# A change to a kernel

A Trainium2 kernel in raw Bass. Each change is traced through the code before it is run; then its result is given, and at the end why.

## The inputs

From the reference program:

~~~python
D_MODEL = 1024
BATCH = 1
SEQ = 256
DEPTH = 1
DEC_BATCH = 8
DEC_SEQ = 8
PAST_LEN = 1024
PAGE_SIZE = 128
HEAD_DIM = 64
N_FOX_HEADS = 8
N_MOBA_HEADS = 8
FOX_WIDTH = N_FOX_HEADS * HEAD_DIM
MOBA_WIDTH = N_MOBA_HEADS * HEAD_DIM
IN_WIDTH = 3 * FOX_WIDTH + N_FOX_HEADS + 3 * MOBA_WIDTH
FOX_QBLOCK = 128
MOBA_BLOCK = 256
MOBA_TOPK = 3
MOBA_QCHUNK = 16
T5_BUCKETS = 32
T5_MAX_DIST = 128
N_GROUPS = 4
EXPERTS_PER_GROUP = 8
N_EXPERTS = N_GROUPS * EXPERTS_PER_GROUP
TOPK_IN_GROUP = 2
D_EXPERT = D_MODEL // 4
MOE_ROW_BLOCK = 128
RMS_EPS = 1e-6
kernel_name = 'hymba_fox_moba_hmoe_decode_step'
~~~

The reference program's inputs, by name, type and shape:

~~~text
x_prompt: float32 [1, 256, 1024]
x_sample: float32 [8, 8, 1024]
cache_fox_k: float32 [1, 80, 128, 8, 64]
cache_fox_v: float32 [1, 80, 128, 8, 64]
cache_fox_logf: float32 [1, 80, 128, 8]
cache_moba_k: float32 [1, 80, 128, 8, 64]
cache_moba_v: float32 [1, 80, 128, 8, 64]
page_table: int32 [8, 8]
c_prompt: float32 [1, 1024]
c_sample: float32 [8, 1024]
w_ada: float32 [1, 1024, 6144]
b_ada: float32 [1, 6144]
g_attn: float32 [1, 1024]
w_in: float32 [1, 1024, 3080]
b_forget: float32 [1, 8]
g_out_fox: float32 [1, 512]
g_out_moba: float32 [1, 512]
t5_bias: float32 [32, 8]
w_out: float32 [1, 1024, 1024]
g_ffn: float32 [1, 1024]
w_router_group: float32 [1, 1024, 4]
b_router_group: float32 [1, 4]
w_router_expert: float32 [1, 1024, 32]
b_router_expert: float32 [1, 32]
w1: float32 [1, 32, 1024, 256]
w3: float32 [1, 32, 1024, 256]
w2: float32 [1, 32, 256, 1024]
g_final: float32 [1024]
~~~

## The kernel

This version passes the check below. Parts that the changes do not touch are left out, as marked.

~~~python
from contextlib import ExitStack
import numpy as np
import concourse.bass as bass
from concourse import mybir
F32 = mybir.dt.float32
I32 = mybir.dt.int32
U32 = mybir.dt.uint32
ALU = mybir.AluOpType
ACT = mybir.ActivationFunctionType
AX = mybir.AxisListType
P = 128
D = 1024
KC = D // P
NP = 256
NB = 8
# ... lines 16 to 25 left out
NSEQ = NB + 1
# ... lines 27 to 37 left out
MOD_SHIFT1, MOD_SCALE1, MOD_GATE1, MOD_SHIFT2, MOD_SCALE2, MOD_GATE2 = range(6)
CONST = {}
_at = 0
for _n, _w in [("ident", P), ("ones", P), ("pick", P), ("pick_own", P), ("causal", 2 * P), ("before", P),
# ... lines 42 to 53 left out
def make_constants():
# ... lines 55 to 59 left out
    put("ident", k == m)
# ... lines 61 to 89 left out
def make_sequence_onehot():
    seq = np.concatenate([np.zeros(NP, int), 1 + np.arange(NS) // NQ])
    return (np.arange(NSEQ)[:, None] == seq[None, :]).astype(np.float32)
def trunk_kernel(nc, ins, outs):
# ... lines 94 to 104 left out
    with ExitStack() as ctx:
        def sb(name, shape, dt=F32):
            return ctx.enter_context(nc.sbuf_tensor(name, shape, dt))
# ... lines 108 to 113 left out
        ring = sb("ring", [P, RS * SLOT])
# ... lines 115 to 117 left out
        work = sb("work", [P, 19456])
        early = work[:, 13824:13824 + NEARLY]
        xh = sb("xh", [P, 2 * KC * NT])
# ... lines 121 to 129 left out
        cst = sb("cst", [P, NCONST])
# ... lines 131 to 133 left out
        ident, ones = const("ident"), const("ones")
        modT = sb("modT", [P, 6 * KC, NSEQ])
        parT = sb("parT", [P, 72])
        wfg = sb("wfg", [P, KC, H])
        wr = sb("wr", [P, KC, NG + NE])
        brow = sb("brow", [P, NG + NE])
        bfg = sb("bfg", [H, 1])
        t5 = sb("t5", [BUCKETS, H])
        t5_far = sb("t5_far", [P, H])
        rstd = sb("rstd", [P, NT])
        lfT = sb("lfT", [H, NT])
        lft = sb("lft", [P, 3, H])
        tables = sb("tables", [P, NB * PAGES], I32)
        table = tables[0:1, :]
        page_no = sb("page_no", [P, 1], I32)
        v_row = sb("v_row", [P, 2 * NB], I32)
        def region(a, n):
            return work[:, a:a + n]
# ... lines 152 to 155 left out
        kt = [region(at, 4096).rearrange("p (c n) -> p c n", c=PC) for at in (10240, 1024)]
# ... lines 157 to 160 left out
        moba_tab = region(14336, H * NP).rearrange("p (h t) -> p h t", h=H)
        p_nat = region(14336, D + NS)
        p_turn = region(15424, D).rearrange("p (q t m) -> p q t m", q=2, t=4)
        p_own = work[0:NS, 16448:16448 + P]
        o_nat = region(16576, 2 * P)
        pick_b = [region(16832 + 256 * i, P) for i in range(2)]
        pick_own_b = [work[0:NS, 16960 + 256 * i:16960 + 256 * i + P] for i in range(2)]
        fox_tab0 = region(16384, H * P).rearrange("p (h t) -> p h t", h=H)
        logf_raw = region(16384, 512)
        logf_tb = region(16896, 512)
        logf_pages = region(5120, PAGE * H)
        logf_turned = region(5120 + PAGE * H, PAGE * H)
        suffix = region(17408, 512)
        near = work[64:, 17920:17920 + P + NQ]
# ... lines 175 to 181 stand in the diff
        par_row = work[0:72, 8832:8832 + P]
        dist_oh = work[0:BUCKETS, 3 * D:3 * D + REV + FWD]
        sq1 = region(0, KC * NT).rearrange("p (k t) -> p k t", k=KC)
        sq = region(14336, KC * NT).rearrange("p (k t) -> p k t", k=KC)
        h_sort = region(0, KC * SORTED).rearrange("p (k t) -> p k t", k=KC)
        h_tok = region(5632, 3 * D).rearrange("p (t d) -> p t d", t=3)
        h_rows = region(5632, ASSIGN // P * D).rearrange("p (j d) -> p j d", j=ASSIGN // P)
        x_tok2 = region(11264, 3 * D).rearrange("p (t d) -> p t d", t=3)
        y_st = region(14336, D).rearrange("p (a n) -> p a n", a=2)
        h_cur = region(16384, 2 * KC * BLK).rearrange("p (a k t) -> p a k t", a=2, k=KC)
        g_tok = xh[:, 0:3 * D].rearrange("p (t d) -> p t d", t=3)
        g2_row = work[0:NSEQ, 17408:17408 + D]
        seq_oh = work[0:NSEQ, 18432:18432 + NT]
        gfin = region(9728, D)
        y_a = region(0, 3 * D).rearrange("p (t d) -> p t d", t=3)
        y_b3 = [region(3072, D), region(4096, D), region(17408, D)]
        small = sb("small", [P, 640])
        c_sig = small[:, 480:480 + KC * NSEQ]
        silu_cT = small[:, 560:560 + KC * NSEQ].rearrange("p (k s) -> p k s", k=KC)
        p_half = sb("p_half", [P, 224])
        stat = p_half[:, 128:]
        gate4, tie4, gate_bias = stat[:, 0:4], stat[:, 4:8], stat[:, 8:12]
        max5, pen5, bias5, sum5 = [stat[:, 12 + 5 * i:17 + 5 * i] for i in range(4)]
        low1, drop1, top1, inv1 = [stat[:, 32 + i:33 + i] for i in range(4)]
        tab_sum = stat[:, 36:40]
        lg = small[:, 0:108].rearrange("p (t n) -> p t n", t=3)
        rt = sb("rt", [P, 254])
        pr_m = rt[:, 0:8].rearrange("p (a n) -> p a n", a=4)
        pr_l = rt[:, 8:16].rearrange("p (a n) -> p a n", a=4)
        pr_p = [(pr_s[:, 0, 0:P], pr_s[:, 0, P:]), (pr_s[:, 1, 0:P], pr_s[:, 1, P:]),
                (small[:, 256:256 + P], small[:, 256 + P:640]), (p_half[:, 0:P], rstd[:, 0:2 * P])]
        g8 = rt[:, 0:24].rearrange("p (t n) -> p t n", t=3)
        gm8 = rt[:, 24:48].rearrange("p (t n) -> p t n", t=3)
        e8 = rt[:, 48:72].rearrange("p (t n) -> p t n", t=3)
        em8 = rt[:, 72:96].rearrange("p (t n) -> p t n", t=3)
        gidf = rt[:, 96:120].rearrange("p (t n) -> p t n", t=3)
# ... lines 218 to 227 left out
        gi8 = sb("gi8", [P, 3, 8], U32)
        ei8 = sb("ei8", [P, 3, 8], U32)
        posu = sb("posu", [P, 6], U32)
        y_row = sb("y_row", [P, NE], U32)
        slotu = sb("slotu", [P, 6], U32)
        sel_e = small[:, 108:204].rearrange("p (t n) -> p t n", t=3)
        A = region(16064, 192).rearrange("p (a t n) -> p a t n", a=2, t=3)
        Asum = small[:, 204:300].rearrange("p (t n) -> p t n", t=3)
        rank = small[:, 300:396].rearrange("p (t n) -> p t n", t=3)
        tmp3 = small[:, 396:492].rearrange("p (t n) -> p t n", t=3)
        place_m = small[:, 492:588].rearrange("p (t n) -> p t n", t=3)
# ... lines 239 to 249 left out
        sq_early = [region(17408, NP), region(17408 + NP, NP), small[:, 0:NP], small[:, NP:2 * NP]]
        root_load = small[:, 639:640]
# ... lines 252 to 257 left out
        start_i = sb("start_i", [1, NE], I32)
        ov_i = sb("ov_i", [1, 2 * MAXOV], I32)
        nov_i = sb("nov_i", [1, 1], I32)
        assert MAXOV == 9
        ps = [ctx.enter_context(nc.psum_tensor(f"ps{i}", [P, 512], F32)) for i in range(8)]
# ... lines 263 to 272 left out
        names = """fin_x fin_scaled v_row pool_set page_in c_exp ada_half ada_row mod_tp head_tp head_ev x_tp
            x_ev_a x_ev_v sq_done ssq_done var_done sqrt_done mod_ev h_done fg_mm fg_v fg_a proj_mm proj_a
            proj_v ktok_tp ktok_ev out_fox out_moba lf_tp lf_ev f_ready f_dma t5_mm t5_ev w_dma tab_dma
            near_in tab_mm tab_rows logf_in logf_pre suf_mm suf_done pr_smm pr_max pr_exp pr_norm pr_tp
            pr_pt pr_pv pr_out o_init q_zero q_set kt_tp kt_a kt_v pick_set cb_mm cb_done s_mm bias_set
# ... lines 278 to 282 left out
        S = {n: sem(n) for n in names}
# ... lines 284 to 288 left out
            return (e, 1) if e <= ES else ((e - ES - 1) % ES, (e - ES - 1) // ES + 2)
        def place_in_turn(turn, k):
            return (k + 1) % ES, turn + 2 + (k + 1) // ES
        PROJ = ([(True, 2, j * P, j) for j in range(8)]
                + [(False, 3, 0, (0, t)) for t in range(3)] + [(True, 3, W + j * P, 8 + j) for j in range(4)]
                + [(True, 4, j * P, 12 + j) for j in range(4)] + [(False, 4, W, (1, t)) for t in range(3)])
        def proj_evac(r):
            transposed, _, _, d = PROJ[r]
            if transposed:
                return qkT[:, d, :], ps[r % 4][:, 0:NT], HD ** -0.5 if d // 4 % 2 == 0 else 1.0
            g, t = d
            n = TILES[t][1]
            return v_tok[0:n, g, t, :], ps[r % 4][0:n, :], 1.0
        def tok_evac(r):
# ... lines 303 to 308 stand in the diff
        WIN_SLOT = {2: 0, 3: 1, 4: 2}
        WIN_IN = {2: 1, 3: 4, 4: 2}
        def key_evac(p, j):
            g, c, q = j // 8, j % 8 // 2, j % 2
            return (kt[g][:, c, 512 * q:512 * q + 512].rearrange("p (a t x) -> p t a x", a=2, t=4),
                    ps[4 + j % 4][:, :].rearrange("p (t a x) -> p t a x", a=2, t=4))
        OUT_ROUNDS = ([(m, 0, NP) for m in range(4)] + [(m, 0, NT) for m in range(4, KC)]
                      + [(m, NP, NT) for m in range(4)])
        OUT_BANK = [4, 5, 6, 7, 2, 3, 4, 5, 6, 7, 2, 3]
        KEY_BANK = [5, 5, 5, 6, 4, 6]
        @block.sync
        def _(sp):
            sp.dma_start(c_row[0:1, :], c_prompt).then_inc(c_in, 16)
            sp.dma_start(c_row[1:NSEQ, :], c_sample).then_inc(c_in, 16)
# ... lines 323 to 513 left out
        def _(act):
            act.dma_start(x_tok[:, 0:2, :], x_prompt[0].rearrange("(t p) d -> p t d", p=P)).then_inc(x_in, 16)
            act.dma_start(x_tok[0:NS, 2, :], x_sample.rearrange("b i d -> (b i) d")).then_inc(x_in, 16)
            at = 0
            for v, n in ((b_ada, 48), (g_attn, 8), (g_ffn, 8), (g_out_fox, 4), (g_out_moba, 4)):
                act.dma_start(par_row[at:at + n, :], v[0].rearrange("(a p) -> a p", p=P)).then_inc(par_in, 16)
                at += n
            act.wait_ge(S["head_tp"], 1)
            nc.scalar.activation(c_sig, ps[4][:, 0:KC * NSEQ], ACT.Exp, scale=-1.0).then_inc(S["c_exp"], 1)
            for k in range(0, KC, 2):
                act.wait_ge(S["x_tp"], k + 1)
                nc.scalar.copy(xT[:, k, :], ps[k % 4][:, 0:NT]).then_inc(S["x_ev_a"], 1)
            for k in range(KC):
                act.wait_ge(*((S["x_ev_a"], k // 2 + 1) if k % 2 == 0 else (S["x_ev_v"], k // 2 + 1)))
                if k == 0:
                    act.wait_ge(S["head_ev"], 2)
# ... lines 530 to 538 stand in the diff
            ada_evac(0)
            ada_evac(1)
            def proj_round(r):
                act.wait_ge(S["proj_mm"], r + 1)
                dst, src, scale = proj_evac(r)
                nc.scalar.activation(dst, src, ACT.Copy, scale=scale).then_inc(S["proj_a"], 1)
            def value_rows_out(g):
                vp, vs, done = ((o_fv_p, o_fv_s, S["out_fox"]), (o_mv_p, o_mv_s, S["out_moba"]))[g]
                vpv = vp[0, 0].rearrange("(t p) h d -> p t (h d)", p=P)
                for t in range(2):
                    act.dma_start(vpv[:, t, :], v_tok[:, g, t, :]).then_inc(done, 16)
                act.dma_start(vs[0].rearrange("b i h d -> (b i) (h d)"), v_tok[0:NS, g, 2, :]).then_inc(done, 16)
            def key_rows_out(g):
                kp, ks_, done = ((o_fk_p, o_fk_s, S["out_fox"]), (o_mk_p, o_mk_s, S["out_moba"]))[g]
# ... lines 553 to 558 left out
            def set_queries(g):
                act.wait_ge(S["q_zero"], g + 1)
                for r in range(2):
                    rows = slice(64 * r, 64 * r + 64)
                    at = 16 * g + 8 * r
                    last = nc.scalar.copy(q_blk[rows, g, :, :, at:at + 8],
# ... lines 565 to 576 left out
            act.wait_ge(S["logf_pre"], 1)
            proj_round(8)
            ada_evac(2)
            proj_round(10)
            act.wait_ge(S["proj_v"], 5)
            act.wait_ge(S["proj_a"], 6)
            value_rows_out(0)
            act.wait_ge(S["f_dma"], 16)
            act.dma_start(fox_tab, scr_f.partition_broadcast(P)).then_inc(S["tab_dma"], 16)
            act.wait_ge(S["lf_ev"], 1)
            act.dma_start(o_fl_p[0, 0].rearrange("(t p) h -> p t h", p=P), lft[:, 0:2, :]).then_inc(S["out_fox"], 16)
            act.dma_start(o_fl_s[0].rearrange("b i h -> (b i) h"), lft[0:NS, 2, :]).then_inc(S["out_fox"], 16)
            proj_round(12)
            key_rows_out(0)
# ... lines 591 to 600 stand in the diff
            value_rows_out(1)
            key_rows_out(1)
            def prompt_turned(n):
                act.wait_ge(S["pr_tp"], n + 1)
                if n >= 2:
                    act.wait_ge(S["pr_pv"], n // 2)
                nc.scalar.copy(pr_pt[:, n % 2, :], ps[4 + n % 2][:, 0:384]).then_inc(S["pr_pt"], 1)
            def prompt_exp(n):
                act.wait_ge(S["pr_max"], 3 * (n + 1))
                for j in range(2):
                    nc.scalar.activation(pr_p[n % 4][j], pr_p[n % 4][j], ACT.Exp,
                                         bias=pr_m[:, n % 4, j:j + 1], accum_out=pr_l[:, n % 4, j:j + 1]
                                         ).then_inc(S["pr_exp"], 1)
            for p in range(9):
# ... lines 615 to 620 stand in the diff
                if p == 5:
                    set_queries(1)
                    nc.scalar.copy(k_own[:, 0:PC, :], qkT[:, PC:2 * PC, NP:])
                    nc.scalar.copy(k_own[:, PC:, :], qkT[:, 3 * PC:4 * PC, NP:]).then_inc(S["q_set"], 1)
            def pick(p):
                nc.scalar.activation(pick_b[p % 2], const("pick"), ACT.Copy, scale=const("of_seq")[:, p:p + 1])
                nc.scalar.activation(pick_own_b[p % 2], const("pick_own", NS), ACT.Copy,
                                     scale=const("of_seq_own", NS)[:, p:p + 1]).then_inc(S["pick_set"], 1)
            def turned_keys(p, j0, j1):
                for j in range(j0, j1, 2):
                    act.wait_ge(S["kt_tp"], 16 * p + j + 1)
                    dst, src = key_evac(p, j)
                    nc.scalar.copy(dst, src).then_inc(S["kt_a"], 1)
            def pair_exp(p):
                act.wait_ge(S["bias_set"], p + 1)
                for n in range(4):
                    q, a = n // 2, n % 2
                    nc.scalar.activation(
                        p_nat[:, 512 * q:512 * q + 512].rearrange("p (t a x) -> p a t x", a=2, t=4)[:, a],
                        ps[q][:, 256 * a:256 * a + 256].rearrange("p (t x) -> p t x", t=4), ACT.Exp,
                        bias=bias5[:, n:n + 1], accum_out=sum5[:, n:n + 1])
                nc.scalar.activation(p_nat[:, D:], ps[2][:, 0:NS], ACT.Exp, bias=bias5[:, 4:5],
                                     accum_out=sum5[:, 4:5]).then_inc(S["p_exp"], 1)
            def pair_turned(p):
                for q in range(2):
                    act.wait_ge(S["p_tp"], 3 * p + q + 1)
                    nc.scalar.copy(p_turn[:, q], ps[6 + q][:, :].rearrange("p (t m) -> p t m", t=4)
                                   ).then_inc(S["p_ev"], 1)
                act.wait_ge(S["p_tp"], 3 * p + 3)
# ... lines 650 to 655 stand in the diff
                    nc.scalar.activation(sq_early[j], oT[:, g * PC + j, 0:NP], ACT.Square).then_inc(S["osq"], 1)
            def prompt_roots():
                for g in range(2):
                    act.wait_ge(S["var_done"], 2 + g)
                    nc.scalar.activation(mr_p[g], mr_p[g], ACT.Sqrt).then_inc(S["sqrt_done"], 1)
            pick(0)
            turned_keys(0, 0, 16)
            pick(1)
            turned_keys(1, 0, 8)
            pair_exp(0)
            turned_keys(1, 8, 16)
            for p in range(NB):
                if 0 < p < NB - 1:
                    turned_keys(p + 1, 0, 16)
# ... lines 670 to 695 left out
            for k in range(KC):
                act.wait_ge(S["h2_normed"], k + 1)
                a, b = [modT[:, m * KC + k, 0:1] for m in (MOD_SCALE2, MOD_SHIFT2)]
                nc.scalar.activation(hT[:, k, 0:NP], hT[:, k, 0:NP], ACT.Identity, scale=a, bias=b
                                     ).then_inc(S["h2_prompt"], 1)
            for r in range(12):
                act.wait_ge(S["htok_tp"], r + 1)
                dst, src = tok_evac(r)
                nc.scalar.copy(dst, src).then_inc(S["htok_ev"], 1)
# ... lines 705 to 709 left out
            for hf in range(2):
                nc.scalar.copy(g2_row[:, 512 * hf:512 * hf + 512], ps[6 + hf][0:NSEQ, :]).then_inc(S["g2_ev"], 1)
            def gate_rows(r):
                act.wait_ge(S["gt_mm"], r + 1)
                t, hf = r // 2, r % 2
                n = TILES[t][1]
                nc.scalar.copy(g_tok[0:n, t, 512 * hf:512 * hf + 512], ps[4 + r % 2][0:n, :]).then_inc(S["gt_ev"], 1)
            for r in range(6):
                gate_rows(r)
            for j in range(ASSIGN // P):
                act.wait_ge(S["sort_tp"], 2 * j + 1)
                nc.scalar.copy(h_sort[:, 0:4, j * P:(j + 1) * P],
# ... lines 722 to 728 left out
            def block_turned(e, par):
                act.wait_ge(S["hid_tp"], e + 1)
                nc.scalar.copy(hid_t[:, par, :, :], ps[6][:, 0:P].rearrange("p (f t) -> p f t", f=FC)
                               ).then_inc(S["hid_t"], 1)
            def block_y_act(par, before, k, used):
# ... lines 734 to 736 left out
                nc.scalar.copy(y_st[0:BLK, par, :], ps[2 + par][0:BLK, :]).then_inc(S["y_ev_a"], 1)
            def store_overflow(i):
                act.wait_ge(S["y_ev_a"], i + NE + 1)
                act.wait_ge(S["y_ev_v"], i + NE + 1)
                for hf in range(2):
                    act.dma_start(scr_y[bass.ds(i * BLK + ASSIGN, BLK), 512 * hf:512 * hf + 512],
                                  y_st[BLK * hf:BLK * hf + BLK, 0, :]).then_inc(S["y_dma0"], 16)
# ... lines 744 to 762 left out
            with act.If(nov > 0):
                with act.Fori(0, nov) as i:
# ... lines 765 to 768 left out
                    nc.scalar.copy(y_st[0:BLK, 0, :], ps[2][0:BLK, :]).then_inc(S["y_ev_a"], 1)
# ... lines 770 to 797 left out
        def _(v):
# ... lines 799 to 809 left out
            tt(silu_cT, ps[4][:, 0:KC * NSEQ].rearrange("p (k s) -> p k s", k=KC),
# ... lines 811 to 821 left out
                rms[0] += 1
                v.wait_ge(S["sqrt_done"], rms[0])
                link(nc.vector.reciprocal(dst, dst))
            def normed(dst, src):
                return tt(dst, src, rstd[:].unsqueeze(1).broadcast_to([P, KC, NT]), ALU.mult)
            def modulate_sample(x, m_scale, m_shift):
                sv = x[:, :, NP:].rearrange("p k (b i) -> p k b i", b=NB)
                a = modT[:, m_scale * KC:(m_scale + 1) * KC, :]
                s = modT[:, m_shift * KC:(m_shift + 1) * KC, :]
                link(tt(sv, sv, a[:, :, 1:].unsqueeze(3).broadcast_to([P, KC, NB, NQ]), ALU.mult))
                return tt(sv, sv, s[:, :, 1:].unsqueeze(3).broadcast_to([P, KC, NB, NQ]), ALU.add)
            v.wait_ge(S["ssq_done"], 1)
            inv_rms(rstd[:], ps[5][:, 0:NT], D)
            v.wait_ge(S["x_ev_a"], 4)
# ... lines 836 to 843 stand in the diff
                a = modT[:, m * KC:(m + 1) * KC, :]
                link(stt(a, a, 1.0, parT[:, at:at + KC].unsqueeze(2).broadcast_to([P, KC, NSEQ]), ALU.add, ALU.mult))
            for m in range(2):
                mod_add(m)
            v.wait_ge(S["mod_ev"], 2)
            mod_gain(MOD_SCALE1, 48)
            modulate_sample(hT, MOD_SCALE1, MOD_SHIFT1)
            for k in range(KC):
                a, b = [modT[:, m * KC + k, 0:1] for m in (MOD_SCALE1, MOD_SHIFT1)]
                ts(hT[:, k, 0:NP], hT[:, k, 0:NP], a, b, ALU.mult, ALU.add).then_inc(S["h_done"], 1)
            v.wait_ge(cst_in, 16)
            v.wait_ge(table_in, 16)
            for a in range(4):
                rows = slice(32 * a, 32 * a + 32)
                ts(v_row[rows, :], tables[rows, :].rearrange("p (g a) -> p g a", a=4)[:, :, a], float(PAGE // 4),
                   const("lane")[rows, :], ALU.mult, ALU.add).then_inc(S["v_row"], 1)
            def proj_round(r):
                v.wait_ge(S["proj_mm"], r + 1)
                dst, src, scale = proj_evac(r)
                ts(dst, src, scale, None, ALU.mult).then_inc(S["proj_v"], 1)
# ... lines 864 to 895 left out
            tv = small[:, 0:128].rearrange("p (c h) -> p c h", c=16)
# ... lines 897 to 900 left out
            link(nc.vector.memset(small[:, 128:256], 0.0))
            link(tt(tv, uv[:, :, 0, :], lv[:, :, 0, :], ALU.add))
            nc.vector.tensor_copy(small[:, 128:256].rearrange("p (b q h) -> p b q h", b=NB, q=2)[:, :, 0],
# ... lines 904 to 912 left out
            mod_add(2)
# ... lines 914 to 917 left out
            nc.vector.tensor_copy(lft[0:NS, 2, :], ps[4][0:NS, 256 + 2 * H:256 + 3 * H]).then_inc(S["lf_ev"], 1)
            key_rows(2)
            proj_round(13)
            v.wait_ge(S["suf_mm"], 1)
            for q in range(2):
                last = nc.vector.tensor_copy(
                    suffix[:, 256 * q:256 * q + 256].rearrange("p (t b h) -> p b t h", t=4, b=NB),
                    ps[5][:, :].rearrange("p (b q t h) -> p q b t h", b=NB, q=2, t=4)[:, q])
            last.then_inc(S["suf_done"], 1)
            mod_add(3)
            proj_round(15)
            v.wait_ge(S["tab_dma"], 16)
            link(tt(fox_tab0, const("causal")[:, P:].unsqueeze(1).broadcast_to([P, H, P]), fox_tab[:, :, 0:P],
# ... lines 931 to 939 stand in the diff
            nc.vector.tensor_copy(tab[64:, 768:D].rearrange("p (t a x) -> p a t x", t=4, a=2)[:, 1],
                                  near[:, 0:P].rearrange("p (x t) -> p t x", t=4))
            nc.vector.tensor_copy(tab[64:, D:].rearrange("p (b j) -> p b j", b=NB),
                                  near[:, P:].unsqueeze(1).broadcast_to([64, NB, NQ]))
            v.wait_ge(S["tab_mm"], 1)
            for q in range(2):
                nc.vector.tensor_copy(tab[0:64, 512 * q:512 * q + 512].rearrange("p (a t x) -> p t a x", a=2, t=4),
                                      ps[5 + 2 * q][0:64, :].rearrange("p (t a x) -> p t a x", a=2, t=4)
                                      ).then_inc(S["tab_rows"], 1)
# ... lines 949 to 955 stand in the diff
            v.wait_ge(S["w_dma"], 16 * 5)
            def prompt_max(n):
                tab = (fox_tab, moba_tab)[n // H][:, n % H, :]
                tab0 = fox_tab0[:, n, :] if n < H else tab[:, P:]
                v.wait_ge(S["pr_smm"], n // 2 + 1)
                if n >= 4:
                    v.wait_ge(S["pr_tp"], n - 3)
                bank = ps[2 * (n // 2 % 2) + n % 2]
                for j, (a, b, bias) in enumerate(((0, P, tab0), (P, 3 * P, tab))):
                    nc.vector.tensor_tensor_reduce(pr_p[n % 4][j], bank[:, a:b], bias, 1.0, NEG,
                                                   ALU.add, ALU.max, pr_m[:, n % 4, j:j + 1]
                                                   ).then_inc(S["pr_max"], 1)
                v.wait_ge(S["pr_max"], 3 * n + 2)
# ... lines 969 to 974 left out
            def prompt_out(p):
                v.wait_ge(S["pr_pv"], p + 1)
                nc.vector.tensor_copy(oT[:, p, 0:NP], ps[6 + p % 2][:, 0:NP]).then_inc(S["pr_out"], 1)
# ... lines 978 to 988 left out
            v.wait_ge(S["tab_rows"], 3)
            nc.vector.tensor_reduce(tab_sum, tab[:, 0:D].rearrange("p (n x) -> p n x", n=4), AX.X, ALU.add
                                    ).then_inc(S["tab_rows"], 1)
# ... lines 992 to 1019 left out
                if p:
                    v.wait_ge(S["o_set"], p)
                link(nc.vector.reduce_sum(inv1, sum5, AX.X))
                link(nc.vector.reciprocal(inv1, inv1))
            def pair_scaled(p):
                v.wait_ge(S["v_done"], p + 1)
                if p:
                    v.wait_ge(S["o_tp"], p)
                ts(o_nat, ps[3][:, 0:2 * P], inv1, None, ALU.mult).then_inc(S["o_set"], 1)
            def pair_output(p):
                v.wait_ge(S["o_tp"], p + 1)
                o = ps[3][:, 2 * P:].rearrange("p (e c g r i) -> p e c g r i", e=2, c=PC, g=2, r=2)
                for g in range(2):
                    for r in range(2):
# ... lines 1034 to 1039 stand in the diff
                if p + 1 < NB:
                    turned_keys(p + 1)
                pair_sums(p)
                if p:
                    pair_output(p - 1)
                if p == 3:
                    for g in range(2):
                        v.wait_ge(S["sqrt_done"], 2 + g)
                        link(nc.vector.reciprocal(mr_p[g], mr_p[g]))
                if p == 4:
                    for k in range(KC):
                        stt(oT[:, k, 0:NP], oT[:, k, 0:NP], parT[:, 64 + k:65 + k], mr_p[k // PC], ALU.mult, ALU.mult
                            ).then_inc(S["on_done"], 1)
                if p + 1 < NB:
# ... lines 1054 to 1071 left out
            def out_round(r):
                m, t0, t1 = OUT_ROUNDS[r]
                v.wait_ge(S["wo_mm"], r + 1)
                bank = ps[OUT_BANK[r]]
                if t1 == NT:
                    link(tt(so.rearrange("p (b i) -> p b i", b=NB),
                            bank[:, NP - t0:NT - t0].rearrange("p (b i) -> p b i", b=NB),
                            gate[:, m, 1:].unsqueeze(2).broadcast_to([P, NB, NQ]), ALU.mult))
                    last = tt(xT[:, m, NP:], xT[:, m, NP:], so, ALU.add)
                if t0 == 0:
                    if t1 == NT:
                        link(last)
                    last = stt(xT[:, m, 0:NP], bank[:, 0:NP], gate[:, m, 0:1], xT[:, m, 0:NP], ALU.mult, ALU.add)
# ... lines 1085 to 1106 left out
            modulate_sample(hT, MOD_SCALE2, MOD_SHIFT2).then_inc(S["h2_normed"], 1)
# ... lines 1108 to 1254 left out
        def _(pe):
            mm, tp = nc.tensor.matmul, nc.tensor.transpose
            pe.wait_ge(cst_in, 16)
            pe.wait_ge(c_in, 32)
            for k in range(KC):
                last = tp(ps[4][:, k * NSEQ:(k + 1) * NSEQ], c_row[:, k * P:(k + 1) * P],
                          const("ident", NSEQ)[:, 0:NSEQ])
            last.then_inc(S["head_tp"], 1)
            pe.wait_ge(x_in, 32)
            for k in range(KC):
                if k >= 4:
                    pe.wait_ge(S["x_ev_a" if k % 2 == 0 else "x_ev_v"], (k - 4) // 2 + 1)
                for t, (t0, n) in enumerate(TILES):
                    last = tp(ps[k % 4][:, t0:t0 + n], x_tok[0:n, t, k * P:(k + 1) * P], const("ident", n)[:, 0:n])
                last.then_inc(S["x_tp"], 1)
            def sum_squares(bank, src, chunks, sig, base, done, freed=None):
                for j, k in enumerate(chunks):
                    pe.wait_ge(sig, base + k + 1)
                    last = mm(ps[bank][:, 0:NT], ones, src[:, k, :], start=(j == 0), stop=(j == len(chunks) - 1))
                    if j == 0 and freed is not None:
                        last.then_inc(freed, 1)
                last.then_inc(done, 1)
            def ada_mm(m):
                if m == 1:
# ... lines 1279 to 1286 stand in the diff
                for k in range(KC):
                    if m == 1 and k == 4:
                        pe.wait_ge(ring_in[ADA_SLOT[m]], 16 * ADA_IN[m])
                    for strip in range(4):
                        last = mm(ps[6 + m % 2][32 * strip:32 * strip + NSEQ, 0:256], silu_cT[:, k, :],
                                  wv[:, k, 256 * strip:256 * strip + 256], start=(k == 0), stop=(k == KC - 1))
                last.then_inc(ring_free[ADA_SLOT[m]], 1)
            def ada_tp(m):
                pe.wait_ge(S["ada_row"], m + 1)
                if m >= 1:
                    pe.wait_ge(S["mod_ev"], m)
                if m == 2:
# ... lines 1299 to 1308 stand in the diff
            pe.wait_ge(S["head_ev"], 2)
            sum_squares(5, sq1, range(KC), S["sq_done"], 0, S["ssq_done"])
            pe.wait_ge(S["o_init"], 1)
            ada_mm(0)
            ada_tp(0)
            ada_mm(1)
            ada_tp(1)
            def forget_gate():
                pe.wait_ge(head_in, 16 * 4)
                for k in range(KC):
                    last = mm(ps[4][0:H, 0:NT], wfg[:, k, :], hT[:, k, :], start=(k == 0), stop=(k == KC - 1))
                last.then_inc(S["fg_mm"], 1)
                mm(ps[7][0:H, 0:REV + FWD], t5[:], dist_oh, start=True, stop=True).then_inc(S["t5_mm"], 1)
            def key_rows(r):
                g, t = r // 3, r % 3
                t0, n = TILES[t]
                if r == 0:
                    pe.wait_ge(S["proj_a"], 4)
                    pe.wait_ge(S["proj_v"], 4)
# ... lines 1328 to 1336 stand in the diff
                    last = tp(ps[KEY_BANK[r]][0:n, c * P:(c + 1) * P], qkT[:, 8 * g + 4 + c, t0:t0 + n], ident)
                    if r == 5 and c == 0:
                        last.then_inc(ring_free[2], 1)
                last.then_inc(S["ktok_tp"], 1)
            def forget_rows():
                pe.wait_ge(S["f_ready"], 2)
                pe.wait_ge(S["mod_ev"], 3)
                for t, (t0, n) in enumerate(TILES):
                    last = tp(ps[4][0:n, 256 + t * H:256 + (t + 1) * H], lfT[:, t0:t0 + n],
                              const("ident", H)[:, 0:H])
                last.then_inc(S["lf_tp"], 1)
            def page_suffix():
                pe.wait_ge(S["ktok_ev"], 3)
                pe.wait_ge(S["logf_pre"], 1)
                pe.wait_ge(small_in, 16 * 6)
                tsum = small[:, 0:128].rearrange("p (c h) -> p c h", c=16)
                later = small[:, 128:256].rearrange("p (c h) -> p c h", c=16)
                bank = ps[5][:, :].rearrange("p (c t h) -> p c t h", c=16, t=4)
                mm(ps[5][:, :], ident, logf_tb, start=True, stop=False)
                mm(bank, const("suf_lo"), tsum.unsqueeze(2).broadcast_to([P, 16, 4, H]), start=False, stop=False)
                mm(bank, const("suf_page"), tsum.unsqueeze(2).broadcast_to([P, 16, 4, H]), start=False, stop=False)
                mm(bank, ones, later.unsqueeze(2).broadcast_to([P, 16, 4, H]), start=False, stop=True
# ... lines 1359 to 1369 stand in the diff
                                  suffix[:, 256 * q + 64 * t:256 * q + 64 * t + 64], ident)
                last.then_inc(S["tab_mm"], 1)
            def proj_round(r):
                transposed, item, col, d = PROJ[r]
                at = WIN_SLOT[item]
                if r in (0, 8, 15):
                    pe.wait_ge(ring_in[at], 16 * WIN_IN[item])
                if r >= 4:
                    pe.wait_ge(S["proj_a" if r % 2 == 0 else "proj_v"], (r - 4) // 2 + 1)
                wv = slot[at].rearrange("p (k e) -> p k e", k=KC)
                for k in range(KC):
                    if r == 0:
                        pe.wait_ge(S["h_done"], k + 1)
# ... lines 1383 to 1397 left out
            key_rows(0)
            proj_round(9)
            ada_mm(2)
            proj_round(10)
            key_rows(1)
            proj_round(11)
            ada_tp(2)
            forget_rows()
            key_rows(2)
            proj_round(12)
            ada_mm(3)
            proj_round(13)
            page_suffix()
# ... lines 1411 to 1427 stand in the diff
            def prompt_scores(p):
                if p >= 2:
                    pe.wait_ge(S["pr_max"], 3 * (2 * p - 3) + 2)
                else:
                    pe.wait_ge(S["tab_rows"], 3)
                c = 8 * (p // 4) + p % 4
                for q0, q1 in ((0, P), (P, NP)):
                    for r in range(2):
                        rows = slice(64 * r, 64 * r + 64)
                        last = mm(ps[2 * (p % 2) + r][:, q0:q0 + q1], qkT[rows, c, q0:q1], qkT[rows, c + 4, 0:q1],
                                  start=True, stop=True)
                last.then_inc(S["pr_smm"], 1)
            def prompt_transpose(n):
                pe.wait_ge(S["pr_norm"], n + 1)
                if n >= 2:
                    pe.wait_ge(S["pr_pt"], n - 1)
                a, b = pr_p[n % 4]
                for j, part in enumerate((a, b[:, 0:P], b[:, P:])):
                    last = tp(ps[4 + n % 2][:, j * P:(j + 1) * P], part, ident)
                last.then_inc(S["pr_tp"], 1)
            def prompt_pv(p):
# ... lines 1449 to 1454 stand in the diff
                        col = (2 * (p % 4) + r) * HD
                        last = mm(o[64 * r:64 * r + 64, q0:q1], v_tok[:, g, t, col:col + HD],
                                  pr_pt[:, r, at:at + P], start=(at < NP), stop=(at != P))
                last.then_inc(S["pr_pv"], 1)
            pe.wait_ge(S["proj_a"], 11)
            pe.wait_ge(S["proj_v"], 11)
            pe.wait_ge(S["ktok_ev"], 6)
            prompt_scores(0)
            for p in range(8 + 2):
                if p < 7:
# ... lines 1465 to 1470 stand in the diff
            def turn_keys(p):
                for g in range(2):
                    pe.wait_ge(k_in[g], 16 * 2 * (p + 1))
                    kd = slot[0][:, 4096 * g:4096 * g + 4096].rearrange("p (q t n) -> p q t n", q=2, t=4)
                    for k in range(8):
                        c, q = k // 2, k % 2
                        j = 8 * g + k
                        if j == 1 and 2 <= p < 4:
                            pe.wait_ge(S["var_done"], p)
                        if j >= 4:
                            pe.wait_ge(S["kt_v" if j % 2 else "kt_a"], 8 * p + (j - 4) // 2 + 1)
                        for t in range(4):
                            last = tp(ps[4 + k % 4][:, t * P:(t + 1) * P], kd[:, q, t, c * P:(c + 1) * P], ident)
# ... lines 1484 to 1504 left out
            def turn_pair(p):
# ... lines 1506 to 1508 left out
                for q in range(2):
                    for t in range(4):
                        last = tp(ps[6 + q][:, t * P:(t + 1) * P], p_nat[:, 512 * q + P * t:512 * q + P * t + P], ident)
                    last.then_inc(S["p_tp"], 1)
                tp(ps[4][0:NS, 0:P], p_nat[:, D:], ident).then_inc(S["p_tp"], 1)
# ... lines 1514 to 1528 left out
                              p_own[:, 32 * c:32 * c + 32], v_tok[0:NS, :, 2, c * P:(c + 1) * P],
                              start=False, stop=True)
                last.then_inc(S["v_done"], 1)
            def turn_output(p):
                pe.wait_ge(S["o_set"], p + 1)
                for g in range(2):
                    last = tp(ps[3][:, 2 * P + g * P:2 * P + (g + 1) * P], o_nat[:, g * P:(g + 1) * P], ident)
                last.then_inc(S["o_tp"], 1)
            def prompt_square_sums(g):
                pe.wait_ge(S["osq"], 4 * g + 4)
                for j in range(PC):
                    last = mm(ps[5][:, 0:NP], ones, sq_early[j], start=(j == 0), stop=(j == PC - 1))
                last.then_inc(S["ossq"], 1)
            pe.wait_ge(S["pr_out"], 8)
# ... lines 1543 to 1548 stand in the diff
            pair_scores(0)
            for p in range(NB):
                if p + 1 < NB:
                    turn_keys(p + 1)
                if p:
                    turn_output(p - 1)
                if p + 1 < NB:
                    pair_scores(p + 1)
                if p < 2:
                    prompt_square_sums(p)
                turn_pair(p)
                pair_values(p)
            turn_output(NB - 1)
            pe.wait_ge(S["wo_in"], 16)
# ... lines 1563 to 1595 left out
            def tok_turn(r):
                src = (xT, hT)[r // 6]
                t, hf = r % 6 // 2, r % 2
# ... lines 1599 to 1601 left out
                for c in range(4):
                    last = tp(ps[4 + r % 4][0:n, c * P:(c + 1) * P], src[:, 4 * hf + c, t0:t0 + n], ident)
# ... lines 1604 to 1627 left out
            for k in range(KC):
                last = tp(ps[6 + k // 4][0:NSEQ, k % 4 * P:(k % 4 + 1) * P], gate2[:, k, :], ident)
# ... lines 1630 to 1632 left out
            def gate_rows(r):
                t, hf = r // 2, r % 2
# ... lines 1635 to 1637 left out
                mm(ps[4 + r % 2][0:n, :], seq_oh[:, t0:t0 + n], g2_row[:, 512 * hf:512 * hf + 512],
# ... lines 1639 to 1641 left out
            for j in range(ASSIGN // P):
# ... lines 1643 to 1646 left out
                for hf in range(2):
                    for k in range(4):
                        last = tp(ps[2 * (j % 2) + hf][:, k * P:(k + 1) * P],
                                  h_rows[:, j].rearrange("p (n k) -> p k n", k=KC)[:, 4 * hf + k], ident)
# ... lines 1651 to 1659 left out
            def block_turn(par):
                tp(ps[6][:, 0:P], hid[:, par, :], ident).then_inc(S["hid_tp"], 1)
            def block_out(k, par, freed):
                for f in range(FC):
                    for hf in range(2):
                        last = mm(ps[2 + par][BLK * hf:BLK * hf + BLK, :], hid_t[:, par, f, :],
                                  w2_of[k][:, f, 512 * hf:512 * hf + 512], start=(f == 0), stop=(f == FC - 1))
# ... lines 1667 to 1736 left out
~~~

## The check

Each version is built for the chip and then run in the instruction-level simulator with its race detector on. The run must end, and the outputs must be finite and agree with the reference within bounds. A version can fail by a data race, a semaphore race, a deadlock, NaN or inf, wrong values, a read of memory that it has not written, or a refusal by the build. The simulator fills memory that was never written with NaN and refuses most reads of bytes that still belong to an earlier tile.

## Change 1, to the kernel above

~~~diff
--- before.py
+++ after.py
@@ -175,7 +175,7 @@
         lft_rep = work[0:NS, 18056:18056 + NB * H]
         tab = region(18368, D + NS)
         x_tok = region(10240, 3 * D).rearrange("p (t d) -> p t d", t=3)
-        ada_row = [region(12800 + 256 * i, 256) for i in range(2)]
+        ada_row = [region(at, 256) for at in (12800, 13056, 12800, 13056, 17408, 17664)]
         az, ez = work[0:H, 13312:13312 + NT], work[0:H, 8192:8192 + NT]
         f_cum = az[:, 0:NP]
         c_row = work[0:NSEQ, 0:D]
@@ -303,6 +303,7 @@
             t, hf = r % 6 // 2, r % 2
             n = TILES[t][1]
             return (x_tok2, h_tok)[r // 6][0:n, t, 512 * hf:512 * hf + 512], ps[4 + r % 4][0:n, :]
+        LATE_ADA = {3: 4, 4: 5}
         ADA_SLOT = [1, 2, 0, 0, 0, 1]
         ADA_FREE = [1, 1, 2, 3, 4, 3]
         ADA_IN = [2, 1, 2, 3, 4, 5]
@@ -530,9 +531,11 @@
                 nc.scalar.activation(sq1[:, k, :], xT[:, k, :], ACT.Square).then_inc(S["sq_done"], 1)
             def ada_evac(m):
                 act.wait_ge(ring_free[ADA_SLOT[m]], ADA_FREE[m])
-                if m >= 2:
+                if m in (2, 3):
                     act.wait_ge(S["mod_tp"], m - 1)
-                nc.scalar.copy(ada_row[m % 2], ps[6 + m % 2][:, 0:256]).then_inc(S["ada_row"], 1)
+                if m == 4:
+                    act.wait_ge(S["tab_rows"], 3)
+                nc.scalar.copy(ada_row[m], ps[6 + m % 2][:, 0:256]).then_inc(S["ada_row"], 1)
             act.wait_ge(S["var_done"], 1)
             nc.scalar.activation(rstd[:], rstd[:], ACT.Sqrt).then_inc(S["sqrt_done"], 1)
             act.wait_ge(S["x_tp"], KC)
@@ -591,10 +594,8 @@
             ada_evac(3)
             proj_round(14)
             set_queries(0).then_inc(S["q_set"], 1)
-            ada_evac(4)
             proj_round(16)
             proj_round(18)
-            ada_evac(5)
             proj_round(20)
             act.wait_ge(S["proj_v"], 11)
             act.wait_ge(S["proj_a"], 11)
@@ -615,6 +616,8 @@
                 for n in (2 * p, 2 * p + 1):
                     if p < 8:
                         prompt_exp(n)
+                if p in LATE_ADA:
+                    ada_evac(LATE_ADA[p])
                 for n in (2 * p - 2, 2 * p - 1):
                     if p >= 1:
                         prompt_turned(n)
@@ -650,6 +653,7 @@
                 nc.scalar.copy(p_own, ps[4][0:NS, 0:P]).then_inc(S["p_ev"], 1)
             def prompt_squares(g):
                 act.wait_ge(S["pr_out"], 8)
+                act.wait_ge(S["mod_tp"], 6)
                 if g:
                     act.wait_ge(S["ossq"], g)
                 for j in range(PC):
@@ -836,8 +840,9 @@
             link(normed(hT, xT))
             def mod_add(m):
                 v.wait_ge(S["mod_tp"], m + 1)
+                bank = ps[3 if m >= 4 else 4]
                 tt(modT[:, KC * m:KC * m + KC, :].rearrange("p (s h) q -> p h s q", h=2),
-                   ps[4][:, 0:256].rearrange("p (h s q) -> p h s q", h=2, s=4)[:, :, :, 0:NSEQ],
+                   bank[:, 0:256].rearrange("p (h s q) -> p h s q", h=2, s=4)[:, :, :, 0:NSEQ],
                    parT[:, KC * m:KC * m + KC].rearrange("p (s h) -> p h s", h=2).unsqueeze(3)
                    .broadcast_to([P, 2, 4, NSEQ]), ALU.add).then_inc(S["mod_ev"], 1)
             def mod_gain(m, at):
@@ -931,9 +936,6 @@
                     ALU.subtract))
             link(tt(fox_tab, const("causal").unsqueeze(1).broadcast_to([P, H, NP]), fox_tab, ALU.subtract))
             proj_round(17)
-            mod_add(4)
-            v.wait_ge(S["mod_ev"], 5)
-            mod_gain(MOD_SCALE2, 56)
             proj_round(19)
             v.wait_ge(S["near_in"], 16 * H)
             link(nc.vector.tensor_copy(tab[64:, 0:D], near[:, 0:1].broadcast_to([64, D])))
@@ -949,7 +951,6 @@
             nc.vector.tensor_copy(tab[0:64, D:], ps[4][0:64, 256:256 + NS]).then_inc(S["tab_rows"], 1)
             v.wait_ge(S["out_fox"], 16 * 8)
             key_rows(3)
-            mod_add(5)
             key_rows(4)
             proj_round(21)
             key_rows(5)
@@ -1034,6 +1035,10 @@
                         rows = slice(64 * r, 64 * r + 64)
                         nc.vector.tensor_copy(oT[rows, 4 * g:4 * g + 4, NP + NQ * p:NP + NQ * p + NQ],
                                               o[rows, g, :, g, r, :]).then_inc(S["o_done"], 1)
+            for m in (4, 5):
+                mod_add(m)
+            v.wait_ge(S["mod_ev"], 6)
+            mod_gain(MOD_SCALE2, 56)
             turned_keys(0)
             pair_bias(0)
             for p in range(NB):
@@ -1279,8 +1284,10 @@
                     pe.wait_ge(S["ada_half"], 16)
                 else:
                     pe.wait_ge(ring_in[ADA_SLOT[m]], 16 * ADA_IN[m])
-                if m >= 2:
+                if m in (2, 3):
                     pe.wait_ge(S["ada_row"], m - 1)
+                if m >= 4:
+                    pe.wait_ge(S["pr_out"], m - 3)
                 if m == 3:
                     pe.wait_ge(S["t5_ev"], 3)
                 wv = slot[ADA_SLOT[m]].rearrange("p (k e) -> p k e", k=KC)
@@ -1299,10 +1306,8 @@
                     pe.wait_ge(S["fg_v"], 1)
                 if m == 3:
                     pe.wait_ge(S["lf_ev"], 1)
-                if m == 5:
-                    pe.wait_ge(S["tab_rows"], 3)
                 for hf in range(2):
-                    last = tp(ps[4][:, hf * P:(hf + 1) * P], ada_row[m % 2][:, hf * P:(hf + 1) * P], ident)
+                    last = tp(ps[3 if m >= 4 else 4][:, hf * P:(hf + 1) * P], ada_row[m][:, hf * P:(hf + 1) * P], ident)
                 last.then_inc(S["mod_tp"], 1)
             pe.wait_ge(par_in, 16 * 5)
             tp(ps[5][:, 0:72], par_row, const("ident", 72)[:, 0:72]).then_inc(S["head_tp"], 1)
@@ -1328,9 +1333,11 @@
                 elif r < 3:
                     pe.wait_ge(S["ktok_ev"], r)
                 elif r == 3:
-                    pe.wait_ge(S["ada_row"], 5)
+                    pe.wait_ge(S["ada_row"], 4)
+                    pe.wait_ge(S["proj_a"], 10)
+                    pe.wait_ge(S["proj_v"], 9)
                 elif r == 4:
-                    pe.wait_ge(S["mod_ev"], 6)
+                    pe.wait_ge(S["tab_rows"], 3)
                 else:
                     pe.wait_ge(S["ktok_ev"], 4)
                 for c in range(PC):
@@ -1359,11 +1366,11 @@
                    ).then_inc(S["suf_mm"], 1)
             def table_rows():
                 pe.wait_ge(S["lf_ev"], 1)
-                pe.wait_ge(S["mod_ev"], 5)
+                pe.wait_ge(S["mod_ev"], 4)
                 mm(ps[4][0:64, 256:256 + NS], lft_rep,
                    const("neg_prefix", NS), start=True, stop=True)
                 pe.wait_ge(S["suf_done"], 1)
-                pe.wait_ge(S["ada_row"], 6)
+                pe.wait_ge(S["ada_row"], 4)
                 for q in range(2):
                     for t in range(4):
                         last = tp(ps[5 + 2 * q][0:64, t * P:(t + 1) * P],
@@ -1411,17 +1418,13 @@
             proj_round(14)
             ada_tp(3)
             proj_round(15)
-            ada_mm(4)
             proj_round(16)
             proj_round(17)
-            ada_tp(4)
             proj_round(18)
-            ada_mm(5)
             proj_round(19)
             table_rows()
             key_rows(3)
             proj_round(20)
-            ada_tp(5)
             key_rows(4)
             proj_round(21)
             key_rows(5)
@@ -1449,6 +1452,8 @@
                 pe.wait_ge(S["pr_pt"], 2 * p + 2)
                 if p >= 2:
                     pe.wait_ge(S["pr_out"], p - 1)
+                if p in (2, 3):
+                    pe.wait_ge(S["ada_row"], p + 3)
                 o, g = ps[6 + p % 2], p // 4
                 for (q0, q1), t, at in (((0, P), 0, 0), ((P, NP), 0, P), ((P, NP), 1, NP)):
                     for r in range(2):
@@ -1465,6 +1470,8 @@
                     prompt_scores(p + 1)
                 if p >= 2:
                     prompt_pv(p - 2)
+                if p in (3, 4):
+                    ada_mm(p + 1)
                 if 1 <= p < 9:
                     prompt_transpose(2 * p - 2)
                     prompt_transpose(2 * p - 1)
@@ -1543,6 +1550,8 @@
             pe.wait_ge(S["pick_set"], 1)
             pe.wait_ge(S["tab_rows"], 4)
             mm(ps[2][:, 64:68], pick_b[0], tab_sum, start=True, stop=True).then_inc(S["cb_mm"], 1)
+            for m in (4, 5):
+                ada_tp(m)
             pe.wait_ge(S["q_set"], 2)
             turn_keys(0)
             pe.wait_ge(S["cb_done"], 1)
~~~

### Trace

1. Hunks in order.
- `ada_row`: six regions. Rounds 4 and 5 go to work columns 17408–17663 and 17664–17919.
- `LATE_ADA = {3: 4, 4: 5}`.
- `ada_evac`: new waits (`mod_tp` for m 2 and 3, `tab_rows` 3 for m 4) and destination `ada_row[m]`.
- ACT: `ada_evac(4)` and `(5)` leave the projection part and enter the prompt loop at p = 3 and 4.
- `prompt_squares`: waits for `mod_tp` 6.
- `mod_add`: bank 3 for m >= 4.
- Vector: `mod_add(4)`, `mod_add(5)` and the SCALE2 gain move to just before `turned_keys(0)`.
- `ada_mm`: m >= 4 waits on `pr_out` m-3.
- `ada_tp`: bank 3 for m >= 4; its `tab_rows` wait goes.
- `key_rows` 3 and 4 and `table_rows`: waits change.
- PE: `ada_mm(4)`, `ada_mm(5)` enter the prompt loop at p = 3 and 4, `prompt_pv(2)`, `(3)` wait on `ada_row` 5, 6, and `ada_tp(4)`, `(5)` come after the `cb_mm` matmul.

2. Does the new `ada_row` overwrite live data? `suffix = region(17408, 512)` covers exactly 17408–17919. Its readers are the transposes in `table_rows`, which signal `tab_mm`. Vector waits `tab_mm` 1 before its two `tab_rows` copies, and the third increment follows. `ada_evac(4)` waits for 3, and `ada_evac(5)` follows it on ACT. `near` begins at 17920, one column past the end. The later tenants `sq_early[0]` and `[1]` use the same columns, and `act.wait_ge(S["mod_tp"], 6)` holds them until both transposes have read the rows.

3. Replaced waits before the prompt part. `key_rows(3)` reads qkT chunks 12–15, written by projection rounds 15–18. Round 18 is the tenth even one (`proj_a` 10) and round 17 the ninth odd one (`proj_v` 9), so both new counts are exact. Its bank is 6, last evacuated by ada round 2, inside `ada_row` 4. `key_rows(4)` uses bank 4, last read by the third `tab_rows` copy, for which it now waits. `table_rows` uses banks 4, 5 and 7: `mod_ev` 4 covers `mod_add(3)`, `suf_done` covers bank 5, and `ada_row` 4 covers ada round 3 in bank 7.

4. Banks 6 and 7 in the prompt loop. At PE p = 3 the order is `prompt_scores(4)`, `prompt_pv(1)` into bank 7, `ada_mm(4)` into bank 6, then transposes 4 and 5. `ada_mm(4)` waits `pr_out` 1, so the reader of `prompt_pv(0)` has finished. `prompt_pv(2)` waits `ada_row` 5 before reusing bank 6. At p = 4 `ada_mm(5)` waits `pr_out` 2 for bank 7, and `prompt_pv(3)` waits `ada_row` 6. The PSUM handover holds.

5. Can the loop deadlock? ACT at p = 3 does exp 6 and 7, then `ada_evac(4)`, which needs `ring_free[0]` 4, counted by window 2 and ada rounds 2, 3 and 4. PE's `ada_mm(4)` needs `prompt_pv(1)`, which needs `pr_pt` 4, delivered by ACT at p = 2. Exp 6 and 7 need `prompt_max(6)` and `(7)`, which need `pr_tp` 3 and 4, delivered by PE at p = 2. No printed cycle appears. The place of `prompt_out(0)` in the Vector loop, and the sync queue's waits on `ring_free`, are left out.

6. The moved matmul's operands: is the stationary operand `silu_cT[:, k, :]` still intact? `silu_cT = small[:, 560:560 + KC * NSEQ]` is 8 × 9 = 72 columns, 560–631 of `small`. Among the softmax buffers, `pr_p[2]` is `(small[:, 256:256 + P], small[:, 256 + P:640])`, whose second part is columns 384–639. This contains all of `silu_cT`.

7. Who writes `pr_p[2][1]`? `prompt_max(n)` writes `pr_p[n % 4][j]` over bank columns 128–383, a full 256 columns, for n = 2, 6, 10 and 14. `prompt_exp(n)` rewrites it in place. So `prompt_max(2)` destroys `silu_cT` with scores of the second head. Formerly both late ada matmuls preceded `prompt_scores(0)` on PE, so the operand was dead by then. Now they read it at p = 3 and 4.

8. Is the overwrite at least ordered with the read? For n = 2, transpose 2 on PE at p = 2 follows `pr_norm` 3, so those writes precede `ada_mm(4)`. For n = 6, `prompt_max(6)` waits `pr_smm` 4 (scores 3, issued at PE p = 2) and `pr_tp` 3 (transpose 2, also p = 2). Neither follows `ada_mm(4)`, so Vector may write columns 384–639 while PE reads 560–631.

9. Does some wait put those writes before the read? `prompt_scores(4)` waits `pr_max` 3·5 + 2 = 17, which ends inside n = 5; `prompt_max(6)` makes counts 19 and 20. `prompt_pv(1)` waits `pr_pt` 4, which ACT signals at p = 2, before exp 6. `ring_in[0]` is a load. The remaining wait is `pr_out` 1, for `prompt_out(0)`. It can follow `pr_pv` 1, from PE p = 2, and would order the n = 6 writes only if Vector placed it after the n = 6 normalisation; that loop is left out. PE's first wait for `pr_norm` 7 is transpose 6 at p = 4, after both ada matmuls. The printed lines thus leave the ACT and Vector writes of n = 6 unordered with the `ada_mm(4)` read.

10. The tail, briefly. Bank 3 last held scores of pair 7, drained before `pr_out` 8. `v.wait_ge(S["mod_ev"], 6)` finishes both reads of bank 3 before Vector goes on to `pair_bias(0)`, whose `bias_set` leads to the first `pair_exp`, so the pair values come later. That part holds.

11. Weighing. The values in `modT` chunks 4 and 5 would be computed from softmax contents instead of silu(c), which is wrong on every schedule. The same overlap also gives an unordered write and read at n = 6, which the race detector should report during the run, before any comparison of outputs. The forecast is a data race on `small`; wrong values are the alternative if the hidden `prompt_out` order happens to close it.

Verdict before the run: it fails with a data race (chance of passing: 3 in 100).

### Result

The version failed with a data race.

~~~text
RaceCondition: Single-core race (core 0)
READ(small) without proper synchronization with prior op WRITE(small) which is Activation instruction #74, but this READ is only synchronized with Activation instructions through #72.
Prior Instruction I-1337 : ACT Activation out=[dt.float32@small_set+384:[[640, 128], [1, 256]], dt.float32@rt_set+13:[[254, 128], [1, 1]]] in=[dt.float32@small_set+384:[[640, 128], [1, 256]], dt.float32@rt_set+5:[[254, 128], [1, 1]], 1, 0] func=ActivationFunctionType.Exp  update:S[pr_exp]++1
Current Instruction I-3858 :  PE Matmult wait:S[pr_out]>=1 out=[dt.float32@ps6_set:[[512, 9], [1, 256]]] in=[dt.float32@ring_set:[[24576, 128], [1, 256]], dt.float32@small_set+560:[[640, 128], [1, 9]]] start_tensor_calc=True stop_tensor_calc=False tile_size=(128, 32) tile_position=(0, 0) 
~~~

## Trying a fix

Steps 6 to 9 found it: write I-1337 is ACT's Exp on `pr_p[2][1]`, `small` 384–639; read I-3858 is moved `ada_mm(4)`, `silu_cT` at 560. Waiting cannot restore silu(c). It needs storage outside the softmax; `rt` 24–95 printedly holds only router tiles.

~~~diff
--- before.py
+++ after.py
@@ -198,5 +198,4 @@
         small = sb("small", [P, 640])
         c_sig = small[:, 480:480 + KC * NSEQ]
-        silu_cT = small[:, 560:560 + KC * NSEQ].rearrange("p (k s) -> p k s", k=KC)
         p_half = sb("p_half", [P, 224])
         stat = p_half[:, 128:]
@@ -207,4 +206,5 @@
         lg = small[:, 0:108].rearrange("p (t n) -> p t n", t=3)
         rt = sb("rt", [P, 254])
+        silu_cT = rt[:, 24:24 + KC * NSEQ].rearrange("p (k s) -> p k s", k=KC)
         pr_m = rt[:, 0:8].rearrange("p (a n) -> p a n", a=4)
         pr_l = rt[:, 8:16].rearrange("p (a n) -> p a n", a=4)
~~~

The 72 columns become `rt` 24–95, clear of `pr_m` and `pr_l` at 0–15, so both late matmuls read intact values and no allocation grows. The printed tenants `gm8`, `e8` and `em8` likely come only with routing. The risks are a left-out early use of `rt`, and a left-out sync-queue reload of ring slots or a `prompt_out` order that this first message hid. A pass is more likely than not. Chance of passing: 70 in 100.

The patched version passed the check.

The run confirms that with `silu_cT` at `rt` 24–95 the moved matmuls pass in the simulator; the patched version was not run on a chip. The patch cures the fault: it adds no wait, keeps every moved round and gives up no overlap. The forecast guessed at left-out lines, an early use of `rt`, the sync queue and `prompt_out`; the pass shows no fault from them.

## Why change 1 failed

The deciding rule, from the message and the code: in SBUF a read must either be ordered against another engine's write or not overlap it, and an operand must keep its values until its last read. Before the change both late ada matmuls came before `prompt_scores(0)` on PE, so `silu_cT` was dead when the softmax took its columns. A chip would be harmed, by the code: `prompt_max(2)` overwrites silu(c) before `ada_mm(4)` on every schedule.

The trace in hindsight. Steps 6 to 9 decided it. Recounts hold: `pr_max` 17 for `prompt_scores(4)`, counts 19 and 20 for `prompt_max(6)`, `ring_free[0]` 4.

Step 7 errs in "scores of the second head": n = 2 is head index 2, the third head. Step 1 errs in calling the `mod_tp` wait of `ada_evac` for m 2 and 3 new: the old `if m >= 2` already made it, and the change only drops it for m 4 and 5.

Step 9 left `pr_out` 1 open because the Vector loop is not printed. The result settles that: the wait did not order this ACT write. Its `rt` columns 5 and 13 belong to n % 4 = 2, and it is the second ACT instruction after the last one synchronized, as the second Exp of n = 6 is after the copy that signals `pr_pt` 4. Step 5 likewise could not see the sync queue; the patched version, which keeps the same moves, shows no deadlock in the simulator. The second fault named, wrong values from an overwritten `silu_cT`, is absent from the patched version, whose `silu_cT` shares no columns with `pr_p`.

To carry over. When a matmul is moved later among other work, list every operand's columns, the stationary one included, and find each alias of those columns whose new tenant may write before the read at its new place has finished.
